# A change to a kernel

A Trainium2 kernel in Tile. Each change is traced through the code before it is run; then its result is given, and at the end why.

## The inputs

From the reference program:

~~~python
D_MODEL = 1024
BATCH = 1
SEQ = 256
DEPTH = 1
D_PLE = 256
RWKV_WIDTH = D_MODEL // 2
RWKV_HEAD = 64
RWKV_HEADS = RWKV_WIDTH // RWKV_HEAD
DECAY_LORA = 64
AAA_LORA = 64
GATE_LORA = 128
GN_EPS = RWKV_HEAD * 1e-5
DIFF_WIDTH = D_MODEL // 2
DIFF_HEADS = 4
DIFF_HEAD_DIM = DIFF_WIDTH // DIFF_HEADS // 2
SUBLN_EPS = 1e-5
Q_BLOCK = 128
D_FF = 4 * D_MODEL
NORM_EPS = 1e-6
RWKV_COLS = 3 * RWKV_WIDTH + DECAY_LORA + AAA_LORA + GATE_LORA
ATTN_COLS = 3 * DIFF_WIDTH
GATE_COLS = 2 * D_MODEL
IN_COLS = RWKV_COLS + ATTN_COLS + GATE_COLS
DEPTH_2 = 2
HEAD_DIM = 64
N_HEADS = D_MODEL // HEAD_DIM
D_MIX = N_HEADS * HEAD_DIM
H_A = N_HEADS // 2
H_B = N_HEADS - H_A
H_C = N_HEADS // 2
H_D = N_HEADS - H_C
D_FF_2 = 256 * ((8 * D_MODEL + 3 * 256 - 1) // (3 * 256))
FFN_RES_WEIGHT = 0.5
MOBA_BLOCK = 256
MOBA_TOPK = 3
MOBA_Q_BLOCK = 64
DILATED_BRANCHES = ((128, 1), (512, 4), (2048, 16))
ROPE_THETA = 10000.0
RMS_EPS = 1e-6
N_EVEN = (DEPTH_2 + 1) // 2
def setup_inputs(seed=0):
    out = dict(first_inputs(seed))
    for name, value in second_inputs(seed + 1).items():
        if name != "x":
            out[name + "_2"] = value
    return out
def setup_inputs(seed=0):
    import zlib
    import numpy as np
    out = dict(_drawn_inputs(seed))
    spreads = {}
    factors = {'rwkv_w2': 8.0,
     'rwkv_a0': 3.825,
     'rwkv_a2': 4.428,
     'rwkv_k_k': 7.146,
     'rwkv_k_a': 3.362,
     'rwkv_lnx_w': 3.559,
     'rwkv_lnx_b': 8.0,
     'lam_k1': 2.771,
     'lam_k2': 4.343,
     'norm_ple_g': 8.0,
     'norm_ffn1_2': 4.858,
     'norm_mix_2': 3.583,
     'g_q_b_2': 8.0,
     'g_k_b_2': 8.0,
     'b_f_2': 3.969,
     'g_q_c_2': 8.0,
     'g_k_c_2': 22.07,
     'g_q_d_2': 24.315,
     'g_k_d_2': 23.197,
     'norm_ffn2_2': 5.701}
    for name, (base, spread) in spreads.items():
        noise = np.random.default_rng([zlib.crc32(name.encode()), seed]).standard_normal(out[name].shape)
        drawn = base * np.exp(spread * noise) if base else spread * noise
        out[name] = jnp.asarray(drawn.astype(out[name].dtype))
    for name, factor in factors.items():
        out[name] = (out[name] * factor).astype(out[name].dtype)
    return out
~~~

## The kernel

This version passes the check below. Parts that the changes do not touch are left out, as marked.

~~~python
from contextlib import ExitStack
import concourse.bass as bass
import concourse.tile as tile
from concourse import mybir
from concourse._compat import with_exitstack
F32 = mybir.dt.float32
F32R = mybir.dt.float32r
BF16 = mybir.dt.bfloat16
I32 = mybir.dt.int32
U8 = mybir.dt.uint8
AF = mybir.ActivationFunctionType
ALU = mybir.AluOpType
AX = mybir.AxisListType
PSUM = bass.MemoryType.PSUM
SEQ = 256
D = 1024
DFF2 = 2816
FF_CHUNKS = [512, 512, 512, 256, 512, 512]
NEG = -1.0e30
KAPPA = 0.6065306597126334
LAMBDA_INIT = 0.8 - 0.6 * 1.0
_C = {}
# ... lines 23 to 31 left out
NCONST = _o
# ... lines 33 to 35 left out
    def put(name, a):
        o, w = _C[name]
        c[:, o:o + w] = a
# ... lines 39 to 65 left out
    cs = np.cos(ang.astype(np.float64)).astype(np.float32)
# ... lines 67 to 72 left out
HOLD_UNITS = 6
class Mark:
    def __init__(self):
        self.done, self.at, self.res = False, 0.0, None
class Side(Mark):
    def __init__(self, gen):
        Mark.__init__(self)
        self.gen, self.due, self.wait = gen, 0.0, ()
class Weave:
    def __init__(self):
        self.t, self.sides = 0.0, []
        self.credit, self.share, self.most = 0.0, 1.2, 1.0
    def earn(self, us):
        self.credit = min(self.most, self.credit + us * self.share)
    def due(self, s):
        at = s.due
        for m in s.wait:
            if not m.done:
                return 1e30
            at = max(at, m.at)
        return at
# ... lines 94 to 104 left out
        s.wait, s.due = (), self.t
# ... lines 106 to 109 left out
    def finish(self, m, lat):
        m.done, m.at = True, self.t + lat
    def spawn(self, gen):
        s = Side(gen)
        self.step(s)
        if not s.done:
            self.sides.append(s)
        return s
    def pump(self, free=False):
        while free or self.credit > 0:
            s = min(self.sides, key=self.due, default=None)
            if s is None or self.due(s) > self.t:
                return
            self.step(s)
    def until(self, cond):
        if not cond():
            self.pump(True)
        while not cond():
            self.t = max(self.t, min(self.due(s) for s in self.sides))
            assert self.t < 1e29, "a stream waits for itself"
            self.pump(True)
    def need(self, m):
        self.until(lambda: m.done)
        self.t = max(self.t, m.at)
        return m.res
class Slots:
    def __init__(self, W, pool, tag, shape, n):
        self.W, self.pool, self.tag, self.shape = W, pool, tag, shape
        self.free = [(0.0, i) for i in range(n)]
    def pop(self):
        at, i = min(self.free)
        self.free.remove((at, i))
        self.W.t = max(self.W.t, at)
        return i, self.pool.tile(self.shape, F32, name=self.tag, tag=f"{self.tag}{i}", bufs=1)
    def put(self, i, lat):
        self.free.append((self.W.t + lat, i))
    def get(self, keep=lambda: 0):
        while len(self.free) <= keep() or min(self.free)[0] > self.W.t:
            yield 0.2
        return self.pop()
    def take(self):
        self.W.until(lambda: self.free)
        return self.pop()
class Ker:
    def __init__(self, ctx, tc, d):
# ... lines 155 to 158 left out
        self.const = ctx.enter_context(tc.tile_pool(name="const", bufs=1))
        self.xp = ctx.enter_context(tc.tile_pool(name="xp", bufs=1))
        self.act = ctx.enter_context(tc.tile_pool(name="act", bufs=2))
        self.ps = ctx.enter_context(tc.tile_pool(name="ps", bufs=1, space=PSUM))
        self.banks = Slots(self.W, self.ps, "b", [128, 512], 8)
        self.quota, self.held = 2, 0
        self.x = [self.xp.tile([128, D], F32, name=f"x{t}") for t in range(2)]
        self.pre = None
        self.holds = []
    def make_ident(self):
        nc = self.nc
        self.ident = self.const.tile([128, 128], F32, name="ident")
        nc.sync.dma_start(out=self.ident, in_=self.cst("ident"))
        self.identb = self.const.tile([128, 128], BF16, name="identb")
        nc.vector.tensor_copy(out=self.identb, in_=self.ident)
    def bank(self):
        i, t = self.banks.take()
        self.held += 1
        return i, t
    def drop(self, b, lat=1.0):
        self.held -= 1
        self.banks.put(b[0], lat)
    def sbank(self):
        return (yield from self.banks.get(lambda: max(0, self.quota - self.held)))
    def sdrop(self, b, lat=1.0):
        self.banks.put(b[0], lat)
    def mm(self, out, lhsT, rhs, start, stop, skip=False):
        n, m = 1, 1
        for s in rhs.shape[1:]:
            n *= s
        for s in lhsT.shape[1:]:
            m *= s
        if rhs.dtype == F32:
            ns = 53 if lhsT.shape[0] <= 32 else 2 * max(n, m) / 1.2
        else:
            ns = max(n / 2.4, m / 1.2)
        self.W.t += ns * 1e-3
        self.nc.tensor.matmul(out=out, lhsT=lhsT, rhs=rhs, start=start, stop=stop, skip_group_check=skip)
    def tr(self, out, src):
        self.W.t += 0.109
        self.nc.tensor.transpose(out=out, in_=src, identity=self.ident)
    def mm3(self, out, lhs, rhs, first, last):
        t = self.W.t
        self.mm(out, lhs[0], rhs[0], first, False)
        self.mm(out, lhs[0], rhs[1], False, False)
        self.mm(out, lhs[1], rhs[0], False, last)
        self.W.earn(self.W.t - t)
        self.W.pump()
    def cst(self, name, a=0, w=None):
        o, n = _C[name]
        w = n if w is None else w
        return self.d["consts"][:, o + a:o + a + w]
    def ctile(self, pool, name):
        t = pool.tile([128, _C[name][1]], F32, name=f"c_{name}", tag=f"c_{name}", bufs=1)
        self.nc.sync.dma_start(out=t, in_=self.cst(name))
        return t
    def bf_const(self, pool, name, stage="stage"):
        n = _C[name][1]
        b = pool.tile([128, n], BF16, name=f"cb_{name}", tag=f"cb_{name}", bufs=1)
        for a in range(0, n, 256):
            w = min(256, n - a)
            t = pool.tile([128, 256], F32, name="stage", tag=stage, bufs=2)
            self.nc.sync.dma_start(out=t[:, :w], in_=self.cst(name, a, w))
            self.nc.vector.tensor_copy(out=b[:, a:a + w], in_=t[:, :w])
        return b
    def bcast_row(self, pool, name, n, tag):
        t = pool.tile([128, n], F32, name=f"row_{tag}", tag=tag, bufs=1)
        self.nc.sync.dma_start(out=t, in_=self.d[name].to_broadcast([128, n]))
        return t
    def open_weights(self, ctx, src, index, raw_bufs, hl_bufs):
        self.unit = unit = UNIT
        self.wsrc, self.index = src, index
        self.rawp = ctx.enter_context(self.tc.tile_pool(name=f"raw{unit}", bufs=raw_bufs))
        self.hls = [(ctx.enter_context(self.tc.tile_pool(name=f"hl{unit}", bufs=hl_bufs)), hl_bufs)]
        self.turn = 0
    def more_weights(self, ctx, bufs):
        self.hls.append((ctx.enter_context(self.tc.tile_pool(name="hlx", bufs=bufs)), bufs))
    def wunit(self, src):
        nc = self.nc
        n = src.shape[1]
        raw = self.rawp.tile([128, self.unit], F32, tag="raw", name="raw")
# ... lines 240 to 246 left out
        hi = pool.tile([128, self.unit], F32R, tag="hi", name="hi")
        lo = pool.tile([128, self.unit], F32R, tag="lo", name="lo")
        self.split(hi[:, :n], lo[:, :n], raw[:, :n], True)
        return hi, lo
    def wblock(self, key):
        u0, kt, n = self.index[key]
        per = min(kt, self.unit // n)
        out = []
        for k0 in range(0, kt, per):
            k1 = min(kt, k0 + per)
            hi, lo = self.wunit(self.wsrc[u0 + k0 // per, :, :(k1 - k0) * n])
            out += [(hi[:, i * n:(i + 1) * n], lo[:, i * n:(i + 1) * n]) for i in range(k1 - k0)]
        return out
    def split(self, hi, lo, src, weights=False):
        self.nc.scalar.activation(out=hi, in_=src, func=AF.Copy)
        i = self.nc.vector.tensor_tensor(out=lo, in0=src, in1=hi.bitcast(F32), op=ALU.subtract)
        if weights:
            for h in self.holds:
                h[1] -= 1
                if -HOLD_UNITS <= h[1] < 0:
                    self.tc.add_manual_dep(i.ins, h[0], mybir.DependencyInfo(mybir.DependencyClass.NoSync, mybir.DependencyReason.DATA), reason="behind a norm")
    def hold(self, inst, skip):
        self.holds = [h for h in self.holds if h[1] >= -HOLD_UNITS] + [[inst.ins.name, skip]]
    def pin_exp_ln(self):
        self.pre = self.tc.keep_in_program_order(self.nc.scalar.preload_act_table_set("natural_log_exp_and_others")).ins
    def act_pinned(self, **kw):
        with self.tc.issue_after(self.pre):
            self.nc.scalar.activation(**kw)
    def rsqrt(self, pool, m, n, tag):
        nc = self.nc
        i = pool.tile([128, n], I32, name=f"rsi_{tag}", tag=f"rsi_{tag}")
        mh = pool.tile([128, n], F32, name=f"rsh_{tag}", tag=f"rsh_{tag}")
        a = pool.tile([128, n], F32, name=f"rsa_{tag}", tag=f"rsa_{tag}")
# ... lines 280 to 291 left out
    def mean_sq(self, x, tag, junk=None):
        if junk is None:
            junk = self.act.tile([128, D], F32, name="h", tag="h", bufs=4)
        ss = self.act.tile([128, 2], F32, name="ss", tag=f"ss{tag}")
        for s in range(2):
            c = slice(s * 512, s * 512 + 512)
            self.nc.scalar.activation(out=junk[:, c], in_=x[:, c], func=AF.Square, scale=D ** -0.5, accum_out=ss[:, s:s + 1])
        return ss, junk
    def rstd(self, ss, tag):
        m = self.act.tile([128, 1], F32, name="ms", tag=f"ms{tag}")
        self.nc.vector.tensor_scalar(out=m, in0=ss[:, 0:1], scalar1=ss[:, 1:2], scalar2=1e-6, op0=ALU.add, op1=ALU.add)
        return self.rsqrt(self.act, m, 1, tag)
    def norm(self, t, g, dst=None, lat=6.0, skip=None):
        if dst is None:
            dst = [self.act.tile([128, 8, 128], F32R, name=n, tag=n) for n in ("hTh", "hTl")]
        ss, h = self.mean_sq(self.x[t], "x")
        r = self.rstd(ss, "x")
        s = self.W.spawn(self.norm_rest(self.x[t], r, g, h, dst, lat, skip))
        s.res = dst
        return s
    def norm_rest(self, x, r, g, h, dst, lat, skip=None):
        for s in range(2):
            c = slice(s * 512, s * 512 + 512)
            i = self.nc.vector.scalar_tensor_tensor(out=h[:, c], in0=x[:, c], scalar=r, in1=g[:, c], op0=ALU.mult, op1=ALU.mult)
        if skip is not None:
            self.hold(i, skip)
        for s in range(2):
            yield lat if s == 0 else 0.3
            yield from self.flip4(h[:, s * 512:s * 512 + 512], dst[0][:, s * 4:s * 4 + 4], dst[1][:, s * 4:s * 4 + 4])
        return 1.6
    def flip4(self, src, hi, lo):
        n = src.shape[1] // 128
        b = yield from self.sbank()
        p = b[1]
        for i in range(n):
            self.tr(p[:, i * 128:(i + 1) * 128], src[:, i * 128:(i + 1) * 128])
        self.split(hi, lo, p[:, :n * 128].rearrange("p (a b) -> p a b", b=128))
        self.sdrop(b, 1.6)
    def flip_side(self, src, hi, lo, lat, wait=()):
        def gen():
            if wait:
                yield wait
            yield lat
            yield from self.flip4(src, hi, lo)
            return 1.6
        s = self.W.spawn(gen())
        s.res = (hi, lo)
        return s
    def mlp(self, pool, hT, names, i, chunks, kind, res, after):
# ... lines 341 to 345 left out
        for ci, w in enumerate(chunks):
# ... lines 347 to 350 left out
            for t, j in order:
# ... lines 352 to 356 left out
                if j == 0:
                    a[t] = pool.tile([128, 512], F32, tag="a", name="a", bufs=4)[:, :w]
                    nc.scalar.activation(out=a[t], in_=p, func=AF.Silu if kind == "swiglu" else AF.Relu)
                if j == nw - 1:
                    nc.vector.tensor_tensor(out=a[t], in0=a[t], in1=p, op=ALU.mult)
                    th = pool.tile([128, 4, 128], F32R, tag="aTh", name="aTh", bufs=5)
                    tl = pool.tile([128, 4, 128], F32R, tag="aTl", name="aTl", bufs=5)
# ... lines 364 to 391 left out
    def attn_consts(self, pool, layer):
        nc = self.nc
        A = self.A = {"causal": self.bf_const(pool, "causal")}
# ... lines 395 to 406 left out
        for g, pair in gains.items():
            if pair not in made:
                r = pool.tile([128, 2, 64], F32, name="grow", tag=f"grow{len(made)}", bufs=1)
# ... lines 410 to 414 left out
        if layer == 1:
            self.fbias = pool.tile([128, 8], F32, name="fbias", tag="fbias", bufs=1)
# ... lines 417 to 419 left out
        for t in range(2):
            st = pool.tile([128, 256], F32, name="stage", tag="stage", bufs=2)
# ... lines 422 to 424 left out
            gc = pool.tile([128, 2, 64], F32, name="gc", tag=f"gc{t}", bufs=1)
            gs = pool.tile([128, 2, 64], F32, name="gs", tag=f"gs{t}", bufs=1)
# ... lines 427 to 431 left out
    def qk_norm(self, pool, p, t, rope, gain, out):
        nc = self.nc
        sq = pool.tile([128, 512], F32, name="sq", tag="sq", bufs=2)
        nc.scalar.activation(out=sq, in_=p, func=AF.Square, scale=0.125)
        ss = pool.tile([128, 8], F32, name="qss", tag="qss")
# ... lines 437 to 439 left out
        qn = pool.tile([128, 512], F32, name="qn", tag="qn", bufs=2)
        v8 = lambda x: x.rearrange("p (h d) -> p h d", d=64)
        nc.vector.tensor_tensor(out=v8(qn), in0=v8(p), in1=r.unsqueeze(2).to_broadcast([128, 8, 64]), op=ALU.mult)
        for i in range(2):
# ... lines 444 to 449 left out
            b = pool.tile([128, 4, 64], F32, name="rb", tag="rb")
# ... lines 451 to 455 left out
    def forget_sums(self, pool, ps):
        nc = self.nc
        lf = []
        for t in range(2):
            x = pool.tile([128, 8], F32, name="fx", tag="fx")
            nc.vector.tensor_tensor(out=x, in0=ps(t), in1=self.fbias, op=ALU.add)
            e = pool.tile([128, 8], F32, name="fe", tag="fe")
            nc.scalar.activation(out=e, in_=x, func=AF.Abs)
            self.act_pinned(out=e, in_=e, func=AF.Exp, scale=-1.0)
            self.act_pinned(out=e, in_=e, func=AF.Ln, bias=1.0)
            l = pool.tile([128, 8], F32, name="lf", tag="lf")
            nc.vector.scalar_tensor_tensor(out=l, in0=x, scalar=0.0, in1=e, op0=ALU.min, op1=ALU.subtract)
            lf.append(l)
        yield 5.0
        b = yield from self.sbank()
        for t in range(2):
            p = b[1][:, t * 8:t * 8 + 8]
            if t:
                self.mm(p, self.A["ones"], lf[0], True, False)
            self.mm(p, self.A["tril"], lf[t], t == 0, True)
            c = pool.tile([128, 8], F32, name="cf", tag=f"cf{t}", bufs=1)
            n = pool.tile([128, 8], F32, name="ncf", tag=f"ncf{t}", bufs=1)
# ... lines 478 to 480 left out
        self.sdrop(b)
    def qk_side(self, pool, kind, g, t, b, qkT):
        nc = self.nc
        p = b[1]
        tok = slice(t * 128, t * 128 + 128)
        i, qk = yield from self.w2.get()
        if kind == "stick":
# ... lines 488 to 491 left out
        elif kind == "forget":
            qa = qk.rearrange("p (h d) -> p h d", d=66)
            self.qk_norm(pool, p, t, False, self.gain[g], qa[:, :, 0:64])
            self.sdrop(b, 5.5)
            one = self.A["ones"][:, 0:4]
# ... lines 497 to 503 left out
            for j in range(2):
                tb = yield from self.sbank()
                tr = tb[1][:66]
                for k in range(4):
# ... lines 508 to 523 left out
    def out_side(self, o, dst):
        b = yield from self.sbank()
        for k in range(2):
            self.tr(b[1][:, k * 128:(k + 1) * 128], o[:, k * 128:(k + 1) * 128])
        dst(b[1][:, :256].rearrange("p (a b) -> p a b", b=128))
        self.sdrop(b, 1.6)
    def softmax_side(self, pool, t, wait, lhs, rhs, vm, mask, cnt, dst):
# ... lines 531 to 533 left out
        l = pool.tile([128, 4], F32, name="l", tag="l", bufs=4)
        P, held = {}, []
        for par in range(2):
# ... lines 537 to 541 left out
            m = pool.tile([128, 2], F32, name="m", tag="m", bufs=4)
# ... lines 543 to 560 left out
        PT = {}
# ... lines 562 to 576 left out
        rl = pool.tile([128, 4], F32, name="rl", tag="rl", bufs=4)
# ... lines 578 to 582 left out
        av = ab[1][:, :256].rearrange("p (h d) -> p h d", d=64)
# ... lines 584 to 588 left out
        o = pool.tile([128, 256], F32, name="o", tag="o", bufs=3)
# ... lines 590 to 594 left out
    def stick_side(self, pool, h, ab, wait, kT, qT, vm):
        nc, mm = self.nc, self.mm
# ... lines 597 to 603 left out
        e = pool.tile([128, 384], F32, name="e", tag="e", bufs=2)
        nc.scalar.activation(out=e, in_=z, func=AF.Abs)
        self.act_pinned(out=e, in_=e, func=AF.Exp, scale=-1.0)
        self.act_pinned(out=e, in_=e, func=AF.Ln, bias=1.0)
# ... lines 608 to 616 left out
        self.act_pinned(out=w[:, :384], in_=z, func=AF.Exp)
# ... lines 618 to 621 left out
        vs = slice(h * 64, h * 64 + 64)
# ... lines 623 to 626 left out
    def stick_group(self, pool, wait, kT, qT, vm, dst):
# ... lines 628 to 632 left out
        for t in range(2):
            o = pool.tile([128, 256], F32, name="o", tag="o", bufs=3)
# ... lines 635 to 641 left out
    def attn_layer(self, pool, hT, layer, after):
# ... lines 643 to 648 left out
        oT = pool.tile([128, 6, 256], F32, name="oT", tag="oT", bufs=1)
# ... lines 650 to 652 left out
        def values(g):
# ... lines 654 to 656 left out
            for t in range(2):
# ... lines 658 to 661 left out
                v = pool.tile([128, 256], F32, name="v", tag="v", bufs=5)
# ... lines 663 to 671 left out
        def queries(g, i):
# ... lines 673 to 675 left out
            if kind == "forget":
                qkT = [pool.tile([128, 4, 256], F32, name="qkT", tag="qkT", bufs=4) for _ in range(2)]
            else:
                qkT = [pool.tile([128, 4, 256], F32, name="qkT", tag="qkT", bufs=4)]
# ... lines 680 to 715 left out
        for t in range(2):
            oTs.append([self.act.tile([128, 8, 128], F32R, name=n, tag=n) for n in ("hTh", "hTl")])
# ... lines 718 to 725 left out
        def out(t, s, ks):
            c = slice(s * 512, s * 512 + 512)
            if (t, s) not in acc:
                acc[t, s] = self.bank()
            p = acc[t, s][1]
            for k in ks:
                self.mm3(p, (oTs[t][0][:, k], oTs[t][1][:, k]), (wo[k][0][:, c], wo[k][1][:, c]), k == 0, k == 7)
            if 7 in ks:
                nc.vector.tensor_tensor(out=self.x[t][:, c], in0=self.x[t][:, c], in1=p, op=ALU.add)
                self.drop(acc[t, s], 1.0)
# ... lines 736 to 748 left out
GROUPS = (2, 3, 0, 1)
ATTN_ORDER = (("qk", 2), ("v", 2), ("qk", 3), ("qk", 0), ("v", 3), ("qk", 1), ("v", 0), ("v", 1))
UNIT = 1024
def ffn_plan(names, i, chunks):
    out, off = [], 0
    for ci, w in enumerate(chunks):
        for n in names[:-1]:
            out.append(((n, i, ci), (0, D), [(off, off + w)]))
        out.append(((names[-1], i, ci), (off, off + w), [(0, D)]))
        off += w
    return out
# ... lines 760 to 774 left out
def second_plan():
    out = []
    for layer in range(2):
        out += ffn_plan(F1, layer, FF_CHUNKS) + attn_plan(layer) + ffn_plan(F2, layer, FF_CHUNKS)
    return out
def weight_index(plan):
    index, u = {}, 0
    for key, (r0, r1), cols in plan:
        kt, n = (r1 - r0) // 128, sum(b - a for a, b in cols)
        index[key] = (u, kt, n)
        per = min(kt, UNIT // n)
        u += -(-kt // per)
    return index, u
# ... lines 788 to 796 left out
        per = min(kt, UNIT // n)
# ... lines 798 to 801 left out
def gain_rows(K, name, i):
    t = K.act.tile([128, D], F32, name="grow", tag="h", bufs=4)
    K.nc.sync.dma_start(out=t, in_=K.d[name][i:i + 1, :].to_broadcast([128, D]))
    return t
FIRST_ROWS = [("rwkv_mu", 14), ("rwkv_w0", 4), ("rwkv_a0", 4), ("rwkv_k_k", 4), ("rwkv_k_a", 4), ("rwkv_r_k", 4)]
MIX_ORDER = (("at", 0), ("gt", 0), ("at", 1), ("at", 2), ("gt", 1), ("at", 3), ("gt", 2), ("gt", 3))
# ... lines 808 to 825 left out
def first_plan():
    out = ffn_plan(("w_ff1", "w_ff2"), 0, FF1_CHUNKS)
    out.append((("w_ple", 0, 0), (0, 256), [(0, D)]))
    out.append((("w_ple_gate", 0, 0), (0, D), [(0, D)]))
    return out
def tok(t):
    return slice(t * 128, t * 128 + 128)
class Mix:
    def __init__(self, K, pool):
        self.K, self.pool, self.nc, self.W = K, pool, K.nc, K.W
        self.f1 = lambda n, tag="f1", bufs=4: pool.tile([128, 256], F32, name=n, tag=tag, bufs=bufs)
        self.one = lambda n, shape, dt=F32: pool.tile(shape, dt, name=n, tag=n, bufs=1)
    def setup(self):
        K, nc, d = self.K, self.nc, self.K.d
        one = self.one
# ... lines 841 to 843 left out
        self.col = {}
# ... lines 845 to 851 left out
        self.w2a2 = one("w2a2", [128, 512])
# ... lines 853 to 869 left out
        self.Y = one("Y", [128, 2, 8, 64])
        nc.gpsimd.memset(self.Y, 0.0)
    def setup_late(self):
        K, nc, d = self.K, self.nc, self.K.d
        self.alibi = K.bf_const(self.pool, "alibi", "pa")
# ... lines 875 to 879 left out
        for i in range(2):
# ... lines 881 to 884 left out
            nc.vector.tensor_reduce(out=e[:, i:i + 1], in_=st[:, 128:192], axis=AX.X, op=ALU.add)
        K.act_pinned(out=e, in_=e, func=AF.Exp)
        self.nlam = self.one("nlam", [128, 1])
        nc.vector.scalar_tensor_tensor(out=self.nlam, in0=e[:, 1:2], scalar=-LAMBDA_INIT, in1=e[:, 0:1], op0=ALU.add, op1=ALU.subtract)
    def feat2(self, key, hT):
        K = self.K
        w = K.wblock(key)
        b = K.bank()
        for i in range(2):
            c = slice(i * 128, i * 128 + 128)
            for k in range(8):
                K.mm3(b[1][:, i * 256:i * 256 + 256], (w[k][0][:, c], w[k][1][:, c]), (hT[0][:, k], hT[1][:, k]), k == 0, k == 7)
        K.held -= 1
        return b
    def shift(self, p, i, *tag):
        nc = self.nc
        c = self.f1("c", *tag)
        nc.scalar.activation(out=c, in_=p, func=AF.Copy, scale=self.omm[:, i:i + 1])
        nc.vector.scalar_tensor_tensor(out=c[:, 1:256], in0=p[:, 0:255], scalar=self.col["rwkv_mu"][:, i:i + 1], in1=c[:, 1:256], op0=ALU.mult, op1=ALU.add)
        return c
    def lora(self, b):
        K, nc, pool = self.K, self.nc, self.pool
        wa = self.shift(b[1][:, 0:256], 12)
        gd = self.shift(b[1][:, 256:512], 13)
        K.sdrop(b, 1.8)
        sgd = self.one("sgd", [128, 256])
        tw = self.f1("tw")
        nc.scalar.activation(out=tw[0:64], in_=wa[0:64], func=AF.Tanh)
        nc.scalar.activation(out=sgd, in_=gd, func=AF.Sigmoid)
        self.sigs, self.aas = [], []
        yield 2.5
        for j in range(4):
            cs = slice(j * 128, j * 128 + 128)
            p = yield from K.sbank()
            K.mm(p[1][:, 0:256], self.w2a2[0:64, cs], tw[0:64], True, True)
            sig = pool.tile([128, 256], F32, name="sig", tag="sig", bufs=4)
            nc.scalar.activation(out=sig, in_=p[1][:, 0:256], func=AF.Sigmoid, bias=self.col["rwkv_w0"][:, j:j + 1])
            K.mm(p[1][:, 256:512], self.w2a2[64:128, cs], wa[64:128], True, True)
            a = pool.tile([128, 256], F32, name="a", tag="aa", bufs=4)
            nc.scalar.activation(out=a, in_=p[1][:, 256:512], func=AF.Sigmoid, bias=self.col["rwkv_a0"][:, j:j + 1])
            K.sdrop(p)
            self.sigs.append(sig)
            self.aas.append(a)
        K.pin_exp_ln()
        self.gt = K.x[1].rearrange("p (t f) -> p t f", t=2)
        for t in range(2):
            p = yield from K.sbank()
            K.mm(p[1], sgd[:, tok(t)], self.g2, True, True)
            nc.scalar.activation(out=self.gt[:, t], in_=p[1], func=AF.Copy)
            K.sdrop(p)
        return 1.0
    def prepare(self, j, b, lora):
        K, nc, pool, f1 = self.K, self.nc, self.pool, self.f1
# ... lines 938 to 941 left out
        kk = f1("kk", "pq", 2)
        nc.scalar.activation(out=kk, in_=k, func=AF.Square, scale=self.col["rwkv_k_k"][:, j:j + 1])
        yield 2.5
        yield [lora] + self.prep[:max(0, j - 1)]
        sig, a = self.sigs[j], self.aas[j]
        cs = f1("cs", "pcs", 2)
        nc.vector.tensor_tensor_scan(out=cs, data0=self.reset, data1=sig, initial=0.0, op0=ALU.mult, op1=ALU.add)
        pb = yield from K.sbank()
        pss = pb[1][:, 0:256]
        K.mm(pss, self.bones, kk, True, True)
        rn = kk
        sq = f1("sq", "pa", 2)
        nc.vector.tensor_scalar(out=sq, in0=pss, scalar1=1e-24, scalar2=2.0 ** 30, op0=ALU.max, op1=ALU.mult)
        K.act_pinned(out=rn, in_=sq, func=AF.Ln)
        K.act_pinned(out=rn, in_=rn, func=AF.Exp, scale=-0.5, bias=self.ln15)
        P = pool.tile([128, 4, 65], F32, name="P", tag="Pd", bufs=2)
        nc.vector.memset(P[:, :, 0:1], 1.0)
        K.act_pinned(out=P[:, :, 1:65], in_=c4(cs), func=AF.Exp, scale=-KAPPA)
        ip = cs
        K.act_pinned(out=ip, in_=ip, func=AF.Exp, scale=KAPPA)
# ... lines 962 to 967 left out
        AR = self.AR[j]
# ... lines 969 to 972 left out
        BK = pool.tile([128, 512], F32, name="BK", tag="BK", bufs=2)
# ... lines 974 to 1003 left out
    def bs(c):
        return slice(64, 128) if c % 2 == 0 else slice(0, 64)
    def inverse(self, H, wait):
        K, nc, G, pool = self.K, self.nc, self.G, self.pool
        U, L, X, Y, Q = (pool.tile([128, 8, 32], F32, name=n, tag=f"inv{n}", bufs=1) for n in "ULXYQ")
        quad = [slice(32 * q, 32 * q + 32) for q in range(4)]
# ... lines 1010 to 1013 left out
        for q in range(4):
            for c in range(2):
                g = G[quad[q], hs, 2 * c + (1 if q < 2 else 0), 32 * (q % 2):32 * (q % 2) + 32]
                eng = nc.vector if c else nc.gpsimd
                eng.tensor_tensor(out=v(U)[quad[q], c], in0=g, in1=self.up4[quad[q]].unsqueeze(1).to_broadcast([32, 4, 32]), op=ALU.mult)
        nc.vector.transpose(out=L, in_=U)
        nc.gpsimd.tensor_tensor(out=X, in0=L, in1=bc(self.i32), op=ALU.add)
        yield 2.5
        b = yield from K.sbank()
        reg = [b[1][:, i * 256:i * 256 + 256].rearrange("p (i t) -> p i t", t=32) for i in range(2)]
        def product(out, lhs, rhs):
            for i in range(8):
                for q in (0, 2, 1, 3):
                    K.mm(out[quad[q], i], lhs(q, i), rhs(q, i), True, True)
        c_of = lambda q, i: 2 * (i // 4) + (1 if q < 2 else 0)
        gl = lambda q, i: G[quad[q], 4 * H + i % 4, c_of(q, i), 32 * (q % 2):32 * (q % 2) + 32]
        at = lambda T: (lambda q, i: T[quad[q], i])
        product(reg[0], at(U), at(L))
        nc.vector.tensor_tensor(out=X, in0=reg[0], in1=X, op=ALU.add)
        yield 0.8
        product(reg[1], at(U), at(X))
        nc.vector.tensor_tensor(out=X, in0=reg[1], in1=bc(self.i32), op=ALU.add)
        nc.vector.transpose(out=Y, in_=X)
        yield 0.9
        for lv in range(3):
            product(reg[0], gl, at(X))
            nc.scalar.activation(out=Q, in_=reg[0], func=AF.Copy)
            yield 0.8
            product(reg[1], at(Y), at(Q))
            nc.vector.copy_predicated(out=X, mask=bc(self.lvl[:, lv]), data=reg[1])
            nc.vector.transpose(out=Y, in_=X)
            yield 1.3
        for p in (0, 2):
            for i in range(8):
                K.mm(reg[0][quad[p + 1], i], G[quad[p], 4 * H + i % 4, c_of(p, i), 32:64], X[quad[p], i], True, True)
            nc.scalar.activation(out=Q[quad[p + 1]], in_=reg[0][quad[p + 1]], func=AF.Copy)
            nc.gpsimd.tensor_copy(out=self.Y[quad[p], :, hs, 0:32], in_=v(Y)[quad[p]])
            nc.gpsimd.tensor_copy(out=self.Y[quad[p + 1], :, hs, 32:64], in_=v(Y)[quad[p + 1]])
        yield 0.8
        for p in (0, 2):
            for i in range(8):
                K.mm(reg[1][quad[p], i], Q[quad[p + 1], i], Y[quad[p + 1], i], True, True)
            nc.vector.tensor_copy(out=self.Y[quad[p], :, hs, 32:64], in_=v(reg[1])[quad[p]])
        K.sdrop(b)
        return 1.0
    def values(self, jj, b):
        K, nc = self.K, self.nc
        c = [self.shift(b[1][:, i * 256:i * 256 + 256], 8 + 2 * jj + i) for i in range(2)]
        K.sdrop(b, 1.8)
        yield 2.2
        p = yield from K.sbank()
        tr = p[1].rearrange("p (t j f) -> p t j f", t=2, j=2)
        for i in range(2):
            for t in range(2):
                K.tr(tr[:, t, i], c[i][:, tok(t)])
        f = slice(jj * 256, jj * 256 + 256)
        for t in range(2):
            nc.scalar.activation(out=self.vt[:, t, f], in_=tr[:, t].rearrange("p j f -> p (j f)"), func=AF.Copy)
        K.sdrop(p, 1.2)
        for c in range(4):
            s = slice(64 * (c % 2), 64 * (c % 2) + 64)
            nc.gpsimd.tensor_copy(out=self.UV[s, c, f], in_=self.vt[s, c // 2, f])
        return 2.5
    def chain(self, H, wait):
        nc, K, G, bs, UV, Y, pool = self.nc, self.K, self.G, self.bs, self.UV, self.Y, self.pool
        S = None
# ... lines 1080 to 1082 left out
        js = (2 * H, 2 * H + 1)
        f = slice(H * 256, H * 256 + 256)
        flat = lambda s, jj: s[:, jj].rearrange("p a v -> p (a v)")
        yield wait
        for c in range(4):
            b = bs(c)
            A = yield from K.sbank()
            r, u = A[1][:, 0:256], A[1][:, 256:512]
            def mix(out, part, cols, first):
                for jj, j in enumerate(js):
                    for hp in range(2):
                        h = 2 * j + hp
                        K.mm(out[part, jj * 128 + hp * 64:jj * 128 + hp * 64 + 64], G[:, h, c, cols * 64:cols * 64 + 64], UV[:, c, h * 64:h * 64 + 64], jj == 0 and hp == 0, True, True)
                    if S is not None:
                        K.mm(out[part, jj * 128:jj * 128 + 128], self.AR[j][:, c, cols], flat(S, jj), False, True, True)
            mix(r, b, 0, True)
            rhs = pool.tile([128, 256], F32, name="rhs", tag=f"rhs{H}", bufs=1)
# ... lines 1100 to 1104 left out
            K.sdrop(A, 1.0)
            yield 0.9
            if c % 2 == 0:
                B = yield from K.sbank()
                y = B[1][:, 256:512]
            if c < 3:
                p = B[1][:, 0:256].rearrange("p (j v) -> p j v", v=128)
# ... lines 1112 to 1114 left out
                for hp in range(2):
                    hs = slice(hp * 64, hp * 64 + 64)
                    dst, src = Sn[hs, :, hp], p[hs, :, hp * 64:hp * 64 + 64]
                    pcb = self.pc[hs, 2 * H:2 * H + 2, c].unsqueeze(2).to_broadcast([64, 2, 64])
# ... lines 1119 to 1123 left out
            mix(y, slice(64 * (c % 2), 64 * (c % 2) + 64), 1, False)
            if c < 3:
                S = Sn
# ... lines 1127 to 1131 left out
    def tail(self, y, t, H, f):
        K, nc, pool = self.K, self.nc, self.pool
        v4 = lambda x: x.rearrange("p (h d) -> p h d", d=64)
        bc = lambda x: x.unsqueeze(2).to_broadcast([128, 4, 64])
        yc = self.oa[t, H] = pool.tile([128, 256], F32, name="oa", tag="sig", bufs=4)
# ... lines 1137 to 1139 left out
        mean = pool.tile([128, 4], F32, name="mean", tag="mean")
        nc.vector.tensor_reduce(out=mean, in_=v4(y), axis=AX.X, op=ALU.add)
        nc.vector.tensor_scalar(out=mean, in0=mean, scalar1=1.0 / 64, scalar2=None, op0=ALU.mult)
        nc.vector.tensor_tensor(out=v4(yc), in0=v4(y), in1=bc(mean), op=ALU.subtract)
        nc.scalar.activation(out=sq, in_=yc, func=AF.Square, scale=0.125)
        var = pool.tile([128, 4], F32, name="var", tag="var")
        nc.vector.tensor_reduce(out=var, in_=v4(sq), axis=AX.X, op=ALU.add)
        nc.vector.tensor_scalar(out=var, in0=var, scalar1=64e-5, scalar2=None, op0=ALU.add)
        r = K.rsqrt(pool, var, 4, "gn")
# ... lines 1149 to 1151 left out
        nc.vector.tensor_tensor(out=yc, in0=yc, in1=self.gt[:, t, f], op=ALU.mult)
    def diff_qk(self, b, t, qkT, v):
        K, nc = self.K, self.nc
        qk = self.f1("qk", "dq", 4)
# ... lines 1156 to 1160 left out
        yield 1.2
        tr = yield from K.sbank()
        for i in range(2):
            K.tr(tr[1][:, i * 128:i * 128 + 128], qk[:, i * 128:i * 128 + 128])
        nc.scalar.activation(out=qkT[:, :, tok(t)], in_=tr[1][:, :256].rearrange("p (a b) -> p a b", a=2), func=AF.Copy)
        K.sdrop(tr, 0.8)
        return 0.8
    def diff_head(self, h, wait, qkT, vs):
        K, nc, pool = self.K, self.nc, self.pool
        yield wait
        l = pool.tile([128, 4], F32, name="dl", tag="dl", bufs=2)
        P = []
        for c in range(2):
            b = yield from K.sbank()
            s = b[1]
            cs = slice(c * 64, c * 64 + 64)
            pp = pool.tile([128, 384], F32, name="dP", tag="dP", bufs=3)
            for t in range(2):
                a, n = 128 * t, 128 * (t + 1)
                o = s[:, a:a + n]
                K.mm(o, qkT[cs, 0, tok(t)], qkT[cs, 1, 0:n], True, False)
                K.mm(o, K.identb, self.alibi[:, h * 256 + 256 - n:h * 256 + 256], False, True)
                m = pool.tile([128, 1], F32, name="dm", tag="dm", bufs=4)
                nc.vector.tensor_reduce(out=m, in_=o, axis=AX.X, op=ALU.max, negate=True)
                K.act_pinned(out=pp[:, a:a + n], in_=o, func=AF.Exp, bias=m, accum_out=l[:, 2 * t + c:2 * t + c + 1])
            K.sdrop(b, 2.2)
            P.append(pp)
        rl = pool.tile([128, 4], F32, name="drl", tag="drl", bufs=2)
        nc.vector.reciprocal(out=rl, in_=l)
        ra = pool.tile([128, 2], F32, name="dra", tag="dra", bufs=2)
# ... lines 1191 to 1194 left out
        yield 4.2
        tr = yield from K.sbank()
        for i in range(3):
            K.tr(tr[1][:, i * 128:i * 128 + 128], P[0][:, i * 128:i * 128 + 128])
        PT = pool.tile([128, 384], F32, name="dPT", tag="dPT", bufs=2)
        nc.scalar.activation(out=PT, in_=tr[1][:, :384], func=AF.Copy)
        K.sdrop(tr, 0.8)
        yield 0.9
        b = yield from K.sbank()
        av = b[1]
        for t in range(2):
            if h % 2 == 0:
                self.ob[t, h // 2] = pool.tile([128, 256], F32, name="ob", tag="aa", bufs=4)
            for k in range(t + 1):
                K.mm(av[:, tok(t)], PT[:, (t + k) * 128:(t + k) * 128 + 128], vs[k], k == 0, k == t)
            nc.vector.tensor_scalar(out=self.ob[t, h // 2][:, h % 2 * 128:h % 2 * 128 + 128], in0=av[:, tok(t)], scalar1=rl[:, 2 * t:2 * t + 1], scalar2=None, op0=ALU.mult)
        K.sdrop(b, 1.0)
        return 0.9
    def diff_norm(self, t):
        K, nc, pool = self.K, self.nc, self.pool
        v2 = lambda x: x.rearrange("p (h d) -> p h d", d=128)
        sq = pool.tile([128, 512], F32, name="dsq", tag="BK", bufs=2)
        for i in range(2):
            nc.scalar.activation(out=sq[:, i * 256:i * 256 + 256], in_=self.ob[t, i], func=AF.Square, scale=128 ** -0.5)
        ss = pool.tile([128, 4], F32, name="dss", tag="dss", bufs=2)
        nc.vector.tensor_reduce(out=ss, in_=v2(sq), axis=AX.X, op=ALU.add)
        nc.vector.tensor_scalar(out=ss, in0=ss, scalar1=1e-5, scalar2=None, op0=ALU.add)
        r = K.rsqrt(pool, ss, 4, "ds")
# ... lines 1223 to 1226 left out
    def project(self, w, oT, gate, t):
        K, nc = self.K, self.nc
        hi, lo = oT
        for s in range(2):
            c = slice(s * 512, s * 512 + 512)
            b = K.bank()
            for k in range(4):
                K.mm3(b[1], (hi[:, k], lo[:, k]), (w[k][0][:, c], w[k][1][:, c]), k == 0, k == 3)
            nc.vector.tensor_tensor(out=gate[t][:, c], in0=gate[t][:, c], in1=b[1], op=ALU.mult)
            K.drop(b, 1.2)
    def first_part(self, x_in):
        K, nc, W, one, pool = self.K, self.nc, self.W, self.one, self.pool
# ... lines 1239 to 1246 left out
        AR = [K.act.tile([128, 2, 4, 2, 64], F32, name="AR", tag="hTh") for _ in range(2)]
        BKt = [K.act.tile([128, 2, 4, 128], F32, name="BKt", tag="hTl") for _ in range(2)]
# ... lines 1249 to 1251 left out
        self.G = one("G", [128, 8, 4, 128])
# ... lines 1253 to 1272 left out
        self.g = [[K.act.tile([128, D], F32, name="gate", tag="h", bufs=4) for _ in range(2)] for _ in range(2)]
        for step, i in MIX_ORDER:
# ... lines 1275 to 1285 left out
            qkT = pool.tile([128, 2, 256], F32, name="qkT", tag="qkT", bufs=2)
            vs, qks = [], []
            for t in range(2):
# ... lines 1289 to 1292 left out
                v = pool.tile([128, 128], F32, name="dv", tag="dv", bufs=4)
# ... lines 1294 to 1298 left out
        oT = [[K.act.tile([128, 8, 128], F32R, name=n, tag=n) for n in ("hTh", "hTl")] for _ in range(2)]
# ... lines 1300 to 1317 left out
    def second_part(self, x_in, after):
        K, nc, W = self.K, self.nc, self.W
        K.quota = 4
# ... lines 1321 to 1323 left out
        for t in range(2):
# ... lines 1325 to 1327 left out
            h = K.act.tile([128, 8, 128], F32R, name="hTh", tag="hTh")
            l = K.act.tile([128, 8, 128], F32R, name="hTl", tag="hTl")
# ... lines 1330 to 1346 left out
SMALL_FIRST = ["norm_mix_g", "norm_mlp_g", "norm_ple_g", "rwkv_lnx_w", "rwkv_lnx_b", "lam_q1", "lam_k1", "lam_q2", "lam_k2", "diff_subln_g"]
SMALL_SECOND = ["norm_ffn1_2", "norm_mix_2", "norm_ffn2_2", "g_q_b_2", "g_k_b_2", "b_f_2", "g_q_c_2", "g_k_c_2", "g_q_d_2", "g_k_d_2"]
def small_inputs(inputs):
    import numpy as np
    out = {n: np.ascontiguousarray(inputs[n]) for n in SMALL_FIRST + SMALL_SECOND}
    out["final_norm_g"] = np.ascontiguousarray(inputs["final_norm_g"]).reshape(1, D)
    for n in ("rwkv_w2", "rwkv_a2", "rwkv_g2", "p"):
        out[n] = np.ascontiguousarray(np.asarray(inputs[n]).reshape(np.asarray(inputs[n]).shape[-2:]))
    out["fv"] = np.ascontiguousarray(np.concatenate([np.asarray(inputs[n]).reshape(w, 128).T for n, w in FIRST_ROWS], 1))
    return out
def ple_values(K, pool):
# ... lines 1358 to 1360 left out
    for t in range(2):
        pt = pool.tile([128, 256], F32, name="pin", tag="pin", bufs=2)
        nc.sync.dma_start(out=pt, in_=K.d["p"][tok(t), :])
        hi = pool.tile([128, 2, 128], F32R, name="pTh", tag="pTh", bufs=2)
        lo = pool.tile([128, 2, 128], F32R, name="pTl", tag="pTl", bufs=2)
        flips.append(K.flip_side(pt, hi, lo, 3.0))
        outs.append(pool.tile([128, D], F32, name="pw", tag="pw", bufs=2))
    def run(t):
        hi, lo = W.need(flips[t])
        for s in range(2):
            c = slice(s * 512, s * 512 + 512)
            b = K.bank()
            for k in range(2):
                K.mm3(b[1], (hi[:, k], lo[:, k]), (w[k][0][:, c], w[k][1][:, c]), k == 0, k == 1)
            nc.scalar.activation(out=outs[t][:, c], in_=b[1], func=AF.Copy)
            K.drop(b)
        return outs[t]
    return run
def ple(K, pool, hT, after):
    nc, W = K.nc, K.W
    K.quota = 4
    pw = ple_values(K, pool)
    w = K.wblock(("w_ple_gate", 0, 0))
    gt = [pool.tile([128, D], F32, name="pg", tag="pg", bufs=2) for _ in range(2)]
    def gate(t):
        h = W.need(hT[t])
        for s in range(2):
            c = slice(s * 512, s * 512 + 512)
            b = K.bank()
            for k in range(8):
                K.mm3(b[1], (h[0][:, k], h[1][:, k]), (w[k][0][:, c], w[k][1][:, c]), k == 0, k == 7)
            nc.scalar.activation(out=gt[t][:, c], in_=b[1], func=AF.Sigmoid)
            K.drop(b)
    def add(t, o):
        for s in range(2):
            c = slice(s * 512, s * 512 + 512)
            nc.vector.tensor_tensor(out=gt[t][:, c], in0=gt[t][:, c], in1=o[:, c], op=ALU.mult)
            nc.vector.tensor_tensor(out=K.x[t][:, c], in0=K.x[t][:, c], in1=gt[t][:, c], op=ALU.add)
        after(t)
# ... lines 1400 to 1404 left out
def final_norm(K, pool, t, g3, g4):
    nc, x = K.nc, K.x[t]
    y = pool.tile([128, D], F32, name="y", tag="y", bufs=2)
# ... lines 1408 to 1413 left out
    m = K.act.tile([128, 1], F32, name="msg", tag="msg")
    r2 = K.act.tile([128, 1], F32, name="r2", tag="r2")
# ... lines 1416 to 1420 left out
    dst = [K.act.tile([128, 8, 128], F32R, name=n, tag=n) for n in ("hTh", "hTl")]
# ... lines 1422 to 1425 left out
def gain_rows(K, name, i, pool=None):
    t = (pool or K.act).tile([128, D], F32, name="grow", tag=f"g{name}" if pool else "h", bufs=1 if pool else 4)
    K.nc.sync.dma_start(out=t, in_=K.d[name][i:i + 1, :].to_broadcast([128, D]))
    return t
SKIPS = {"mix": (3, 8), "mlp": (3, 8), "ple": (3, 8), "ffn": (3, 8), "attn": (3, 8)}
PHASES = []
for _l in range(2):
    PHASES += [("ffn", F1, _l, "norm_ffn1_2"), ("attn", None, _l, "norm_mix_2"), ("ffn", F2, _l, "norm_ffn2_2")]
def second_block(K, out, hT, phases=PHASES):
    tc, nc = K.tc, K.nc
    for n, (kind, names, layer, _) in enumerate(phases):
# ... lines 1437 to 1439 left out
        def after(t):
            if nxt:
                new.append(K.norm(t, g, skip=SKIPS[kind][t]))
            else:
                nc.sync.dma_start(out=out[t * 128:(t + 1) * 128, :], in_=K.x[t])
        with tc.tile_pool(name=f"ph{n}", bufs=2) as pool:
# ... lines 1446 to 1450 left out
def full_plan():
    return mix_plan() + first_plan() + second_plan()
@with_exitstack
def kernel_body(ctx: ExitStack, tc: tile.TileContext, d, out):
    index, _ = weight_index(full_plan())
    K = Ker(ctx, tc, d)
    K.open_weights(ctx, d["w"], index, 3, 5)
    with tc.tile_pool(name="mix", bufs=2) as pool:
# ... lines 1459 to 1466 left out
    with tc.tile_pool(name="mlp", bufs=2) as pool:
        K.mlp(pool, hT, ("w_ff1", "w_ff2"), 0, FF1_CHUNKS, "relu2", 1.0, lambda t: hP.append(K.norm(t, g2, skip=SKIPS["mlp"][t])))
    hF = []
    with tc.tile_pool(name="ple", bufs=2) as pool:
# ... lines 1471 to 1474 left out
def kernel(**inputs):
# ... lines 1476 to 1484 left out
    for name, a in given.items():
        arrays[f"in_{name}_dram"] = a
        d[name] = nc.dram_tensor(f"in_{name}_dram", a.shape, _mybir.dt.from_np(a.dtype), kind="ExternalInput").ap()
    out = nc.dram_tensor("out_0_dram", (SEQ, D), F32, kind="ExternalOutput").ap()
# ... lines 1489 to 1493 left out
~~~

## The check

Each version is built for the chip and then run in the instruction-level simulator with its race detector on. The run must end, and the outputs must be finite and agree with the reference within bounds. A version can fail by a data race, a semaphore race, a deadlock, NaN or inf, wrong values, a read of memory that it has not written, or a refusal by the build. The simulator fills memory that was never written with NaN and refuses most reads of bytes that still belong to an earlier tile. Tile gives a tile its slot at its first write; tiles of one tag take their slots in the order in which the code first writes them, while other ready work may be reordered; a deadlock over slots is found when the kernel is built. The race detector takes semaphore waits and drains, with what follows from them, as order. Queue order serves between TensorE's matmuls and transposes, except in the row-tile case below; on another engine it does not order a compute instruction's write after an earlier compute instruction's read, whatever the distance. It also counts as data races, when nothing orders them, two engines on one PSUM bank and 32-partition quadrant, reads included; two matmuls from different row tiles of one tiling mode into one bank and quadrant; and two Pool instructions in which different Q7 cores both read or both write the same 16 partitions, the cores being counted from each operand's start partition. A wait on an engine's compute instruction covers its earlier compute instructions. Most reads of SBUF or PSUM bytes last written under another tensor's name are refused, padding included.

## Change 1, to the kernel above

~~~diff
--- before.py
+++ after.py
@@ -473,6 +473,8 @@
             if t:
                 self.mm(p, self.A["ones"], lf[0], True, False)
             self.mm(p, self.A["tril"], lf[t], t == 0, True)
+        for t in range(2):
+            p = b[1][:, t * 8:t * 8 + 8]
             c = pool.tile([128, 8], F32, name="cf", tag=f"cf{t}", bufs=1)
             n = pool.tile([128, 8], F32, name="ncf", tag=f"ncf{t}", bufs=1)
             nc.vector.tensor_copy(out=c, in_=p)
@@ -917,9 +919,9 @@
             cs = slice(j * 128, j * 128 + 128)
             p = yield from K.sbank()
             K.mm(p[1][:, 0:256], self.w2a2[0:64, cs], tw[0:64], True, True)
+            K.mm(p[1][:, 256:512], self.w2a2[64:128, cs], wa[64:128], True, True)
             sig = pool.tile([128, 256], F32, name="sig", tag="sig", bufs=4)
             nc.scalar.activation(out=sig, in_=p[1][:, 0:256], func=AF.Sigmoid, bias=self.col["rwkv_w0"][:, j:j + 1])
-            K.mm(p[1][:, 256:512], self.w2a2[64:128, cs], wa[64:128], True, True)
             a = pool.tile([128, 256], F32, name="a", tag="aa", bufs=4)
             nc.scalar.activation(out=a, in_=p[1][:, 256:512], func=AF.Sigmoid, bias=self.col["rwkv_a0"][:, j:j + 1])
             K.sdrop(p)
@@ -1043,16 +1045,18 @@
             nc.vector.copy_predicated(out=X, mask=bc(self.lvl[:, lv]), data=reg[1])
             nc.vector.transpose(out=Y, in_=X)
             yield 1.3
+        for i in range(8):
+            for p in (0, 2):
+                K.mm(reg[0][quad[p + 1], i], G[quad[p], 4 * H + i % 4, c_of(p, i), 32:64], X[quad[p], i], True, True)
         for p in (0, 2):
-            for i in range(8):
-                K.mm(reg[0][quad[p + 1], i], G[quad[p], 4 * H + i % 4, c_of(p, i), 32:64], X[quad[p], i], True, True)
             nc.scalar.activation(out=Q[quad[p + 1]], in_=reg[0][quad[p + 1]], func=AF.Copy)
             nc.gpsimd.tensor_copy(out=self.Y[quad[p], :, hs, 0:32], in_=v(Y)[quad[p]])
             nc.gpsimd.tensor_copy(out=self.Y[quad[p + 1], :, hs, 32:64], in_=v(Y)[quad[p + 1]])
         yield 0.8
+        for i in range(8):
+            for p in (0, 2):
+                K.mm(reg[1][quad[p], i], Q[quad[p + 1], i], Y[quad[p + 1], i], True, True)
         for p in (0, 2):
-            for i in range(8):
-                K.mm(reg[1][quad[p], i], Q[quad[p + 1], i], Y[quad[p + 1], i], True, True)
             nc.vector.tensor_copy(out=self.Y[quad[p], :, hs, 32:64], in_=v(reg[1])[quad[p]])
         K.sdrop(b)
         return 1.0
@@ -1102,13 +1106,9 @@
             for i in range(4):
                 K.mm(u[b, i * 64:i * 64 + 64], Y[b, c // 2, 4 * H + i], rhs[b, i * 64:i * 64 + 64], True, True)
             nc.vector.tensor_copy(out=UV[b, c, f], in_=u[b])
-            K.sdrop(A, 1.0)
             yield 0.9
-            if c % 2 == 0:
-                B = yield from K.sbank()
-                y = B[1][:, 256:512]
             if c < 3:
-                p = B[1][:, 0:256].rearrange("p (j v) -> p j v", v=128)
+                p = A[1][:, 0:256].rearrange("p (j v) -> p j v", v=128)
                 for jj, j in enumerate(js):
                     K.mm(p[:, jj], self.BKt[j][:, c], UV[:, c, j * 128:j * 128 + 128], True, True)
                 Sn = states[c % 2]
@@ -1121,6 +1121,10 @@
                         nc.vector.tensor_tensor(out=dst, in0=dst, in1=pcb, op=ALU.mult)
                     else:
                         nc.vector.tensor_tensor(out=dst, in0=src, in1=pcb, op=ALU.mult)
+            K.sdrop(A, 1.4)
+            if c % 2 == 0:
+                B = yield from K.sbank()
+                y = B[1][:, 0:256]
             mix(y, slice(64 * (c % 2), 64 * (c % 2) + 64), 1, False)
             if c < 3:
                 S = Sn
@@ -1177,12 +1181,13 @@
             pp = pool.tile([128, 384], F32, name="dP", tag="dP", bufs=3)
             for t in range(2):
                 a, n = 128 * t, 128 * (t + 1)
-                o = s[:, a:a + n]
-                K.mm(o, qkT[cs, 0, tok(t)], qkT[cs, 1, 0:n], True, False)
-                K.mm(o, K.identb, self.alibi[:, h * 256 + 256 - n:h * 256 + 256], False, True)
+                K.mm(s[:, a:a + n], qkT[cs, 0, tok(t)], qkT[cs, 1, 0:n], True, False)
+                K.mm(s[:, a:a + n], K.identb, self.alibi[:, h * 256 + 256 - n:h * 256 + 256], False, True)
+            for t in range(2):
+                a, n = 128 * t, 128 * (t + 1)
                 m = pool.tile([128, 1], F32, name="dm", tag="dm", bufs=4)
-                nc.vector.tensor_reduce(out=m, in_=o, axis=AX.X, op=ALU.max, negate=True)
-                K.act_pinned(out=pp[:, a:a + n], in_=o, func=AF.Exp, bias=m, accum_out=l[:, 2 * t + c:2 * t + c + 1])
+                nc.vector.tensor_reduce(out=m, in_=s[:, a:a + n], axis=AX.X, op=ALU.max, negate=True)
+                K.act_pinned(out=pp[:, a:a + n], in_=s[:, a:a + n], func=AF.Exp, bias=m, accum_out=l[:, 2 * t + c:2 * t + c + 1])
             K.sdrop(b, 2.2)
             P.append(pp)
         rl = pool.tile([128, 4], F32, name="drl", tag="drl", bufs=2)
@@ -1203,10 +1208,11 @@
         b = yield from K.sbank()
         av = b[1]
         for t in range(2):
+            for k in range(t + 1):
+                K.mm(av[:, tok(t)], PT[:, (t + k) * 128:(t + k) * 128 + 128], vs[k], k == 0, k == t)
+        for t in range(2):
             if h % 2 == 0:
                 self.ob[t, h // 2] = pool.tile([128, 256], F32, name="ob", tag="aa", bufs=4)
-            for k in range(t + 1):
-                K.mm(av[:, tok(t)], PT[:, (t + k) * 128:(t + k) * 128 + 128], vs[k], k == 0, k == t)
             nc.vector.tensor_scalar(out=self.ob[t, h // 2][:, h % 2 * 128:h % 2 * 128 + 128], in0=av[:, tok(t)], scalar1=rl[:, 2 * t:2 * t + 1], scalar2=None, op0=ALU.mult)
         K.sdrop(b, 1.0)
         return 0.9
~~~

### Trace

1. The hunks in order.
- `forget_sums`: the loop is split, so all matmuls into `b[1][:, 0:16]` come before the reads into `cf{t}` and `ncf{t}`.
- `lora`: the matmul into `p[1][:, 256:512]` moves above the `sig` activation, directly behind the matmul into `p[1][:, 0:256]`. Both use one PSUM tile.
- `inverse`: the two closing matmul loops swap nesting (`i` outside, `p` inside), and the readers of `reg[0]` and `reg[1]` move behind them.
- `chain`: the state product `p` moves from `B[1][:, 0:256]` to `A[1][:, 0:256]`. `K.sdrop(A)` and the taking of `B` move later, and `y` becomes `B[1][:, 0:256]`.
- `diff_head`, scores: the four matmuls into `s` come first, then the `dm` reduces and Exp activations.
- `diff_head`, values: the three matmuls into `av` come first, then the `ob` writes.

2. `lora`, operands of the now adjacent pair.
- First: `K.mm(p[1][:, 0:256], self.w2a2[0:64, cs], tw[0:64], True, True)`. Both operands start at SBUF partition 0 with 64 rows. `cs` is 128 wide, so the output covers PSUM partitions 0 to 127.
- Second: `K.mm(p[1][:, 256:512], self.w2a2[64:128, cs], wa[64:128], True, True)`. The operands start at partition 64 with 64 rows, and the output again covers partitions 0 to 127.
- The Trainium skill, "TensorE: Matmul & The Clock Gate", states that the row of the tile position comes from where the operands start in SBUF. The first matmul is row tile 0 and the second is row tile 64, both of shape 64 rows by 128 columns, so one tiling mode.
- `p` comes from `K.banks`, shape `[128, 512]` in F32: 2048 bytes per partition, one whole bank. Columns 0:256 and 256:512 share that bank in all four quadrants.

3. What ordered this pair before the change? The sequence was matmul one, the `sig` activation reading `p[1][:, 0:256]`, then matmul two. ScalarE waited for matmul one because it reads that result. Matmul two waited for the ScalarE read, since two engines on one bank of a tile are serialized. That chain of two semaphore waits placed matmul two after the completion of matmul one.

4. What orders it now? Take j = 0.
- Nothing on another engine touches `p` between the two matmuls.
- Matmul two reads `w2a2[64:128, 0:128]`, loaded in `setup`, and `wa[64:128]`, written by `shift` before the `yield 2.5`. Neither producer depends on matmul one.
- The slot-reuse wait for the bank is met before the first write to `p` and refers to the previous tile.
- Only queue order on TensorE remains, and the check excludes queue order across row tiles.
- The Trainium skill, "PSUM — Partial Sum Buffer", says that different row tiles must not access one bank at the same time, that software has to synchronize them, and that such writes raise a collision or give wrong sums.

The same holds for j = 1, 2, 3 with `cs` = 128:256, 256:384, 384:512. No `yield` stands between the two calls. If the scheduler delays matmul one for `tw` and issues matmul two first, the pair is still unordered, only reversed. An unrelated matmul slipping between them could order the pair only by waiting on something that follows the first, and it would have to happen on all four trips. Finding: two row tiles write one bank and quadrant with no wait between them.

5. `lora`, values. Matmul two has start=True and clears the bank's written-bits, not its data. Matmul one is a complete group, so `sig` still reads correct numbers. The fault in step 4 is one of ordering only.

6. `forget_sums`. For t = 0 there is one matmul, `tril` with start and stop, into columns 0:8. For t = 1, `ones` starts columns 8:16 and `tril` accumulates with start False. The start at t = 1 clears bits after group 0 is complete, and nothing adds to columns 0:8 again. Both `lf` tiles are 128 rows, so there is no row tiling. The second loop rebuilds `p` for each t. The rest of that loop is partly left out. This hunk closes.

7. `inverse`, first swapped loop. For p = 0 the operands are in `quad[0]` (row 0) and the output in `quad[1]`. For p = 2 the operands are at row 64 and the output in `quad[3]`. The row tiles alternate, but the output quadrants differ, so the alternating pair shares no bank and quadrant.
Do earlier writes to those quadrants from other row tiles stay ordered? The last `product(reg[1], ...)` wrote `quad[1]` from row 32 and `quad[3]` from row 96. The new matmuls read `X`, written by `copy_predicated(out=X, ..., data=reg[1])`, which waited for that whole product. That wait orders both values of p.

8. `inverse`, second swapped loop. For p = 0, row 32 writes `quad[0]`. For p = 2, row 96 writes `quad[2]`. The outputs are disjoint again. Each reads `Q[quad[p + 1]]`, copied by ScalarE after all sixteen matmuls of the first loop, so these matmuls follow every earlier write to the bank. The GpSimd copies keep their order and operands. Every matmul is start and stop, so the values hold.

9. `chain`. Bank `A` holds `r` in 0:256 and `u` in 256:512.
- The `u` matmuls have 64 rows starting at `b`: partition 64 for c = 0 and 2, partition 0 for c = 1 and 3.
- The `p` matmuls now write `A[1][:, 0:256]` and read `UV[:, c, ...]`. That was written by `tensor_copy(out=UV[b, c, f], in_=u[b])`, which waited for the `u` matmuls, so they are ordered.
- `r` was read into `rhs` before the `u` matmuls, which consume `rhs`, so overwriting `r` is safe. Part of that read is in lines left out.
- `y` takes c = 0 in partitions 0:64 and c = 1 in 64:128 of one `B`, each opened by `jj == 0 and hp == 0`, in separate quadrants.
- `A` is now held while no new bank is requested. `K.sdrop(A, 1.4)` precedes `K.sbank()` for `B`. At odd c the stream holds `A` and `B`, two banks as before.
- The release of `B` is in lines left out.

No fault shows here.

10. `diff_head`, scores. For t = 0 the columns are 0:128, and for t = 1 they are 128:384. The order is QK (64 rows at `cs`), alibi (128 rows), QK, alibi. Within one bank both QK matmuls use the same `cs`, hence the same row tile, and the alibi matmul is untiled. Group 0 ends before group 1 starts, so the cleared bits do no harm. Banks for c = 0 and c = 1 are distinct tiles. Each `dm` tile is read by its Exp directly after being written, so four slots suffice.

11. `diff_head`, values. t = 0 has k = 0 into columns 0:128. t = 1 has k = 0 and 1 into columns 128:256, with start at k = 0. All have 128 rows. The `ob` tiles of tag `aa` are first written in the same order as before. The matmuls do not wait for an `ob` slot, so no cycle is added.

12. Weighing. Steps 5 to 11 show no wrong value, no unwritten read, no new tile and no slot cycle, so the build should succeed. Step 4 shows a row-tile bank conflict in `lora`, early in the kernel and on four trips, with the ordering chain of step 3 removed. The forecast is a data race reported at the two matmuls into `p[1]` in `lora`.

Verdict before the run: it fails with a data race (chance of passing: 6 in 100).

### Result

The version failed with a data race.

~~~text
PsumBankConflict: PSUM bank conflict (core 0): PE WRITE(b_294) and the earlier PE WRITE(b_294) both use PSUM bank 6, partitions 0-31, and nothing orders them: the earlier instruction is PE instruction #89 and engine PE is only synchronized with PE instructions through #64. PSUM collision: two Tensor Engine matmuls from different row tiles (stationary operands at SBUF partitions 0 and 64, tiling mode 64x128) write the same PSUM bank quadrant (partitions 0-127 and 0-127) without ordering. The PE array runs different row tiles of one tiling mode concurrently; on trn2 this is NRT error 1004 (PSUM_COLLISION) at 4 or more fp32 columns per matmul and silently wrong sums at 1-2 columns.
Prior Instruction I-295 :  PE Matmult wait:S[Activation_49]>=18 out=[dt.float32@b_294_set:[[512, 128], [1, 256]]] in=[dt.float32@tw_254_set:[[256, 64], [1, 256]], dt.float32@w2a2_232_set:[[512, 64], [1, 128]]] start_tensor_calc=True stop_tensor_calc=True tile_size=(64, 128) tile_position=(0, 0)  update:S[PE_49]++1
Current Instruction I-296 :  PE Matmult wait:S[DMAHW0_49]>=32 out=[dt.float32@b_294_set+256:[[512, 128], [1, 256]]] in=[dt.float32@c_247_set+16384:[[256, 64], [1, 256]], dt.float32@w2a2_232_set+32768:[[512, 64], [1, 128]]] start_tensor_calc=True stop_tensor_calc=True tile_size=(64, 128) tile_position=(64, 0)  update:S[PE_49]++1
~~~

## Trying a fix

Step 4 found it: I-295 and I-296 are the `lora` pair on b_294, tiles (0, 0) and (64, 0). I-296 waits only on DMAHW0_49, covering PE through #64, not #89. Restoring the `sig` read between them supplies the missing wait without another bank; the other hunks stay.

~~~diff
--- before.py
+++ after.py
@@ -920,7 +920,7 @@
             p = yield from K.sbank()
             K.mm(p[1][:, 0:256], self.w2a2[0:64, cs], tw[0:64], True, True)
-            K.mm(p[1][:, 256:512], self.w2a2[64:128, cs], wa[64:128], True, True)
             sig = pool.tile([128, 256], F32, name="sig", tag="sig", bufs=4)
             nc.scalar.activation(out=sig, in_=p[1][:, 0:256], func=AF.Sigmoid, bias=self.col["rwkv_w0"][:, j:j + 1])
+            K.mm(p[1][:, 256:512], self.w2a2[64:128, cs], wa[64:128], True, True)
             a = pool.tile([128, 256], F32, name="a", tag="aa", bufs=4)
             nc.scalar.activation(out=a, in_=p[1][:, 256:512], func=AF.Sigmoid, bias=self.col["rwkv_a0"][:, j:j + 1])
~~~

The `sig` activation waits for the first matmul, and the second waits for that activation because both use one bank, so the row tiles are ordered for every j. No tile or bank is added. The remaining risk is a second fault that the early report hid, in `inverse` or in the moved `A` and `B` of `chain`, whose left-out lines cannot be checked. The printed operands show ordered or disjoint writes there, so a pass is likely. Chance of passing: 88 in 100.

The patched version passed the check.

The pass confirms that the order restored in `lora` removes the fault, and it leaves the hunks that were kept without a report; the patched version was not run on a chip. The patch cures the fault and gives up one line of the change, the early second matmul. A separate bank for each row tile was another place to mend. One correction: "covering PE through #64" credits `DMAHW0_49`, but the message gives #64 without naming a wait as its source.

## Why change 1 failed

The rule stands in the message and in the Trainium skill, "PSUM — Partial Sum Buffer": different row tiles of one tiling mode may not write one bank and quadrant at once, and software must order them. Before the change the `sig` read stood between the two matmuls and ordered them. A chip would be harmed too (not run): each matmul writes 256 fp32 columns, and that page reports error 1004 from 4 columns up.

The trace in hindsight. Step 4 decided it, resting on the row tiles of step 2 and the lost waits of step 3. The message shows the two matmuls in code order, which settles the doubt about a reversed pair.

The two semaphore waits of step 3 are Tile's and are not printed in the code; the passes of the original kernel and of the patched version, which has the same order in `lora`, support them.

Steps 6 and 9 rested partly on left-out lines of `forget_sums` and `chain`. The patched version changes `lora` alone and passes, so the check accepts those hunks. The trace named no second fault.

To carry over. When a change takes away the wait between two matmuls into the same PSUM bank, as by moving one above the ScalarE or VectorE read that separated them, compare the SBUF start partitions of their operands. If they are different row tiles of one tiling mode writing the same bank and quadrant, disjoint columns and queue order do not order them.
